# A change to a kernel

A Trainium2 kernel in raw Bass. Each change is traced through the code before it is run; then its result is given, and at the end why.

## The inputs

From the reference program:

~~~python
D_MODEL = 1024
BATCH = 1
SEQ = 128
DEPTH = 4
DEC_BATCH = 1
DEC_SEQ = 128
PAST_LEN = 128
GRID_W = 64
N_MIXERS = 3
N_POOL_LAYERS = (DEPTH + 2) // 3
N_ATTN_LAYERS = (DEPTH + 1) // 3
N_FOURIER_LAYERS = DEPTH // 3
POOL_WINDOWS = (2, 4, 8, 16)
POOL_GROUPS = 4
POOL_CH = D_MODEL // POOL_GROUPS
HEAD_DIM = 64
N_HEADS = D_MODEL // HEAD_DIM
WIN_ROWS = 8
WIN_COLS = 16
FOURIER_GROUPS = 4
N_EXPERTS = 16
N_EXPERT_GROUPS = 4
EXPERTS_PER_GROUP = N_EXPERTS // N_EXPERT_GROUPS
TOP_K = 2
D_EXPERT = 512
EPS = 1e-6
ATTN_SCALE = HEAD_DIM ** -0.5
kernel_name = 'hybrid_pool_natten_fourier_moe_dit_step'
_drawn_inputs = setup_inputs
def setup_inputs(seed: int = 0) -> dict:
    key = jax.random.key(seed)
    kk = jax.random.split(key, 24)
    D = D_MODEL
    def nrm(k, shape, s):
        return jax.random.normal(k, shape, jnp.float32) * s
    return {
        'x_prompt': nrm(kk[0], (BATCH, SEQ, D), 1.0),
        'x_sample': nrm(kk[1], (DEC_BATCH, DEC_SEQ, D), 1.0),
        'cache_k': nrm(kk[2], (DEC_BATCH, N_ATTN_LAYERS, PAST_LEN, N_HEADS, HEAD_DIM), 1.0),
        'cache_v': nrm(kk[3], (DEC_BATCH, N_ATTN_LAYERS, PAST_LEN, N_HEADS, HEAD_DIM), 1.0),
        'c': nrm(kk[4], (DEC_BATCH, D), 1.0),
        'c_ctx': nrm(kk[5], (D,), 1.0),
        'ada_w': nrm(kk[6], (DEPTH, D, 6 * D), 0.5 * D ** -0.5),
        'ada_b': nrm(kk[7], (DEPTH, 6 * D), 0.01),
        'norm1_g': 1.0 + nrm(kk[8], (DEPTH, D), 0.1),
        'norm2_g': 1.0 + nrm(kk[9], (DEPTH, D), 0.1),
        'pool_w': nrm(kk[10], (N_POOL_LAYERS, POOL_GROUPS, POOL_CH, POOL_CH), POOL_CH ** -0.5),
        'pool_scale': 1.0 + nrm(kk[11], (N_POOL_LAYERS, D), 0.1),
        'attn_wqkv': nrm(kk[12], (N_ATTN_LAYERS, D, 3 * D), D ** -0.5),
        'attn_wo': nrm(kk[13], (N_ATTN_LAYERS, D, D), D ** -0.5),
        'attn_rpb': nrm(kk[14], (N_ATTN_LAYERS, N_HEADS, 2 * WIN_ROWS - 1, 2 * WIN_COLS - 1), 0.1),
        'fourier_w': nrm(kk[15], (N_FOURIER_LAYERS, D, D), D ** -0.5),
        'router_w': nrm(kk[16], (D, N_EXPERTS), D ** -0.5),
        'router_b': nrm(kk[17], (N_EXPERTS,), 0.01),
        'moe_w_gate': nrm(kk[18], (DEPTH, N_EXPERTS, D, D_EXPERT), D ** -0.5),
        'moe_w_up': nrm(kk[19], (DEPTH, N_EXPERTS, D, D_EXPERT), D ** -0.5),
        'moe_w_down': nrm(kk[20], (DEPTH, N_EXPERTS, D_EXPERT, D), D_EXPERT ** -0.5),
        'final_norm_g': 1.0 + nrm(kk[21], (D,), 0.1),
    }
def setup_inputs(seed=0):
    import zlib
    import numpy as np
    out = dict(_drawn_inputs(seed))
    spreads = {}
    factors = {}
    for name, (base, spread) in spreads.items():
        noise = np.random.default_rng([zlib.crc32(name.encode()), seed]).standard_normal(out[name].shape)
        drawn = base * np.exp(spread * noise) if base else spread * noise
        out[name] = __import__('jax').numpy.asarray(drawn.astype(out[name].dtype))
    for name, factor in factors.items():
        out[name] = (out[name] * factor).astype(out[name].dtype)
    return out
~~~

## The kernel

This version passes the check below. Parts that the changes do not touch are left out, as marked.

~~~python
from contextlib import ExitStack
import numpy as np
import concourse.bass as bass
from concourse import mybir
F32 = mybir.dt.float32
F32R = mybir.dt.float32r
I32 = mybir.dt.int32
ALU = mybir.AluOpType
ACT = mybir.ActivationFunctionType
AX_X = mybir.AxisListType.X
P = 128
D = 1024
DB = D // P
SEQ = 128
NSEQ = 2
T = NSEQ * SEQ
DEPTH = 4
HEADS = 16
HD = 64
PAIRS = HEADS // 2
E = 16
GROUP = 4
NG = E // GROUP
F = 512
FB = F // P
SLOTS = 64
MAX_ROUNDS = T // SLOTS
EPS = 1e-6
SCALE = HD ** -0.5
GRID_W = 64
# ... lines 31 to 33 left out
HALF = D // 2
# ... lines 35 to 58 left out
LAYER_UNITS = NG * NU
PEELED = 3
EARLY = [{7: "rows"}] + [{1: "gates", 2: "turned", 7: "rows"}] * (DEPTH - 1)
LATE = [{44: "spare", 54: "channels", 64: "x"}] + [
    {34: "behind", 44: "spare", 54: "channels", 64: "x"}] * (DEPTH - 1)
SIDES = [{**EARLY[l], **LATE[l]} for l in range(DEPTH)]
SIDES_BEFORE = [sum(len(of) for of in SIDES[:l]) for l in range(DEPTH + 1)]
# ... lines 66 to 70 left out
for _l in range(DEPTH):
# ... lines 72 to 81 left out
for _l in range(DEPTH):
# ... lines 83 to 85 left out
B_GU, B_T, B_Y, B_G, B_ACC = 0, 1, 2, 3, 4
# ... lines 87 to 89 left out
ACTS = 3
GATES_W = 2 * GROUP
TURNED_W = SEQ + GATES_W
HT_BANKS = [[0, 1, 2, B_ACC + 2], [B_ACC, B_ACC + 1, B_ACC + 2, B_ACC + 3]]
# ... lines 94 to 100 stand in the diff
GROWN_BY = {3 * l + c: 2 * l + c for l in range(DEPTH) for c in (1, 2)}
C_IDENT, C_TRI, C_ONES, C_IOTA, C_SEL = 0, 128, 256, 384, 512
C_LIMITS, C_BEFORE, C_THRESH, C_PARTS, C_END = 1024, 1027, 1043, 1083, 1099
VALS = NSEQ * NG + NSEQ
def host_constants():
    i = np.arange(P)
    base = np.zeros((P, C_END), np.float32)
# ... lines 108 to 110 left out
    base[:, C_IOTA:C_IOTA + P] = (i % SLOTS)[None, :]
# ... lines 112 to 117 left out
    base[:, C_LIMITS:C_LIMITS + 3] = SLOTS * np.arange(1, 4)[None, :]
    j = np.arange(GROUP)
    base[:, C_BEFORE:C_BEFORE + 16] = (j[None, :] < j[:, None]).reshape(1, 16)
    base[:, C_THRESH:C_THRESH + 4 * VALS] = np.concatenate([np.tile(j - 1, NSEQ * NG), np.tile(j - 2, NSEQ)])[None, :]
# ... lines 122 to 141 left out
    both = np.concatenate([np.cos(wc), np.sin(wc)], axis=1) / 16.0
# ... lines 143 to 148 left out
def build(nc, x_prompt, x_sample, cache_k, cache_v, c, c_ctx, ada_w, ada_b, norm1_g, norm2_g, pool_w,
          pool_scale, attn_wqkv, attn_wo, attn_rpb, fourier_w, router_w, router_b, moe_w_gate, moe_w_up,
          moe_w_down, final_norm_g, k_base, k_pool, k_attn, k_four,
          y_prompt, y_sample, new_cache_k, new_cache_v):
    ctx = ExitStack()
    with ctx:
        def sb(name, shape, dt=F32, stack=ctx):
            return stack.enter_context(nc.sbuf_tensor(name, shape, dt))
        def sem(name):
            return ctx.enter_context(nc.semaphore(name))
        x = sb("x", [P, NSEQ, D])
        ring = sb("ring", [P, RING, UNIT])
        const = sb("const", [P, C_END])
        mods = sb("mods", [P, DEPTH, 6 * DB, NSEQ])
        amul = sb("amul", [P, DEPTH, 2, DB, NSEQ])
# ... lines 164 to 167 left out
        gb = sb("gb", [P, NSEQ, D])
        bias = gb.rearrange("p s (h k) -> p (s h) k", k=P)
        y = gb[:, 0, :].rearrange("p (s d) -> p s d", s=NSEQ)
        acts = gb[:, 1, 0:ACTS * FB * SLOTS].rearrange("p (a j c) -> p a j c", a=ACTS, j=FB)
        g2x = sb("g2x", [P, NSEQ, HALF])
# ... lines 173 to 177 left out
        ms = sb("ms", [P, NSEQ])
        rt = sb("rt", [P, NSEQ])
        rs = sb("rs", [P, NSEQ])
        newton = sb("newton", [P, NSEQ])
        posx = sb("posx", [P, MAX_ROUNDS * NG + 1, NSEQ, GROUP])
        gx = sb("gx", [P, NG, NSEQ, GROUP])
        rounds = sb("rounds", [P, DEPTH], I32)
        r_sc = sb("r_sc", [P, NSEQ, E])
        r_val = sb("r_val", [P, VALS, GROUP])
        r_ge = sb("r_ge", [P, VALS, 16])
        r_by = sb("r_by", [P, 2, VALS, GROUP])
        r_pair = r_by[:, :, :, :].rearrange("p i n e -> p (i n e)")[:, 0:NSEQ * NG * 6].rearrange("p (n i) -> p n i", i=6)
        mstat = r_ge[:, 0:2, 0:12].rearrange("p a (i n) -> p a i n", i=3)
        r_top = sb("r_top", [P, VALS, GROUP])
# ... lines 192 to 194 left out
        r_pm = sb("r_pm", [P, NSEQ, NG, GROUP])
        r_cnt = sb("r_cnt", [P, 8])
        gslot = sb("gslot", [P, GROUP])
        spare = sb("spare", [P, UNIT])
        gpair = sb("gpair", [P, GROUP, 2])
# ... lines 200 to 203 left out
        iota = const[:, C_IOTA:C_IOTA + SLOTS]
        limits = const[:, C_LIMITS:C_LIMITS + 3]
        before = const[:, C_BEFORE:C_BEFORE + 16]
        thresh = const[:, C_THRESH:C_THRESH + 4 * VALS].rearrange("p (n e) -> p n e", e=GROUP)
        parts = const[:, C_PARTS:C_PARTS + E]
        cond = vecs[:, 0:16]
        with ExitStack() as moe:
            hT = sb("hT", [P, DB, T], F32, moe)
            xh = sb("xh", [P, NSEQ, D], F32, moe)
            h_hi = sb("h_hi", [P, NSEQ, D], F32R, moe)
            h_lo = sb("h_lo", [P, NSEQ, D], F32R, moe)
            xg = sb("xg", [P, DB, GROUP, SLOTS], F32, moe)
            onehot = sb("onehot", [P, NSEQ, GROUP, P], F32R, moe)
            onehotT = sb("onehotT", [P, GROUP * NSEQ, TURNED_W], F32R, moe)
            gu = sb("gu", [P, FB, P], F32, moe)
            sg = sb("sg", [P, FB, SLOTS], F32, moe)
            sb("moe_end", [P, FB, SLOTS], F32, moe)
        with ExitStack() as moe2:
            sb("moe2_hT", [P, DB, T], F32, moe2)
            y_hi = sb("y_hi", [P, NSEQ, HALF], F32R, moe2)
            y_lo = sb("y_lo", [P, NSEQ, HALF], F32R, moe2)
# ... lines 225 to 251 left out
        with ExitStack() as last:
            sb("last_experts", [P, 13 * D + 64], F32, last)
            gain = sb("gain", [P, D], F32, last)
# ... lines 255 to 276 left out
        ps = ctx.enter_context(nc.psum_tensor("ps", [P, 8, 512], F32))
        bias_dram = nc.dram_tensor("bias_rows", [3, P, HEADS], F32, kind="Internal").ap()
# ... lines 279 to 302 left out
        s_sq = sem("s_sq")
        s_ms = sem("s_ms")
        s_rt = sem("s_rt")
        s_rs = sem("s_rs")
# ... lines 307 to 315 left out
        s_kc = sem("s_kc")
# ... lines 317 to 361 left out
        s_yf = sem("s_yf")
# ... lines 363 to 367 left out
        s_guc = sem("s_guc")
        s_turn = sem("s_turn")
        s_silu = sem("s_silu")
        s_prod = sem("s_prod")
# ... lines 372 to 377 stand in the diff
        Q0, K0, CK_TURNS, K_TURN0, V0, Q1A, Q1B, K1A, K1B, V1A, K_TURN1, V1B = 0, 2, 4, 6, 7, 9, 10, 11, 12, 13, 14, 15
        JOBS = "adad" + "aaa" + "ad" + "adad" + "aad"
        JOB_BANK = [0, 4, 5, 6, 7, 0, 4] + [5, 4] * 4 + [5]
        CLOSES = {Q0 + 1: 0, K0 + 1: 2, V0 + 1: 4, Q1B: 1, K1B: 3, V1B: 5}
# ... lines 382 to 384 left out
        SUM_BANKS = [0, 1, 2, B_ACC + 2]
        SPECTRUM_BANKS = [4, 5, 7, 6]
        COS, SIN = SEQ // 2 + 1, SEQ // 2 - 1
        SINES_AT = 2 * NSEQ * COS
# ... lines 389 to 392 left out
        def _(sp):
            def load(at, src):
                sp.dma_start(ring[:, at % RING, :], src).then_inc(s_slot[at % RING], 16)
            def load_wide(at, src):
                sp.dma_start(ring[:, at % RING, :].rearrange("p (b n) -> p b n", n=512), src).then_inc(s_slot[at % RING], 16)
            def room(at, l, base):
                if at >= RING:
                    sp.wait_ge(s_used, used(USE_OF[at - RING], l, base))
            def before_experts(l, base):
                for n, (kind, a, b) in enumerate(BEFORE_EXPERTS[l]):
# ... lines 403 to 407 left out
                    elif kind == "pool":
                        sp.dma_start(ring[:, at % RING, :].rearrange("p (g b d) -> p g b d", g=4, b=2),
# ... lines 410 to 416 left out
            def load_side(v, l):
                kind, e, h = GROUP_UNITS[v % NU]
                side = SIDES[l][v]
                sp.dma_start(sides[side], half(kind, l, v // NU * GROUP + e, h)).then_inc(s_side[side], 16)
            def load_late(l):
# ... lines 422 to 425 left out
                sp.wait_ge(s_lg, l + 1)
                load_side(7, l)
                sp.wait_ge(s_tok, 4 * (l + 1))
                load_side(at["channels"], l)
                sp.wait_ge(s_x_held, l + 1)
                load_side(at["x"], l)
            def first_round(l, base):
                n = 0
                for v in range(LAYER_UNITS):
                    if v in SIDES[l]:
                        continue
                    if n == AHEAD_OF_SIDES and l > 0:
                        sp.wait_ge(s_xr, 4 * (l + 1))
                        sp.wait_ge(s_kv, 32)
# ... lines 440 to 446 left out
                    load(at, half(kind, l, v // NU * GROUP + e, h))
                    n += 1
            def group(l, base, k):
                it = sp.snap(base + k)
                e0 = sp.snap((k & (NG - 1)) * GROUP)
                for v, (kind, e, h) in enumerate(GROUP_UNITS):
                    u = EXPERTS_AT[l] + v
                    sp.wait_ge(s_used, used(u - RING, l, it))
                    sp.sem_inc(s_issue, 1)
                    load(place(u + PEELED * NU, l), half(kind, l, e0 + e, h))
            base = 0
            for l in range(DEPTH):
                before_experts(l, base)
                first_round(l, base)
                sp.wait_ge(s_rounds, l + 1)
                n = sp.value_load(rounds[0:1, l:l + 1], min_val=1, max_val=MAX_ROUNDS)
                with sp.If(n > 1):
# ... lines 464 to 474 stand in the diff
            def ada_bias(t):
                if t >= 2:
                    pool.wait_ge(s_rows, t - 1)
# ... lines 478 to 495 left out
            pool.dma_start(kpool[:, :, :].rearrange("p g t -> p (g t)"), k_pool).then_inc(s_kc, 16)
# ... lines 497 to 507 left out
            for r in range(2):
                for kr in range(2):
                    src = bass.AP(tensor=bias_dram.tensor, offset=((kr - r + 1) * P + 1) * HEADS,
                                  ap=[[HEADS, GRID_W], [1, GRID_W * HEADS]])
                    pool.dma_start(braw[r * GRID_W:(r + 1) * GRID_W, kr, :, :].rearrange("p k h -> p (k h)"), src).then_inc(s_bias, 16)
# ... lines 513 to 521 left out
            pool.dma_start(kfour[:, :], k_four).then_inc(s_kc, 16)
# ... lines 523 to 526 left out
            pool.dma_start(kpool[:, :, :].rearrange("p g t -> p (g t)"), k_pool).then_inc(s_kc, 16)
            pool.wait_ge(s_behind, DEPTH - 1)
            pool.dma_start(gain[:, :], final_norm_g.partition_broadcast(P)).then_inc(s_kc, 16)
        @block.scalar
        def _(ac):
# ... lines 532 to 543 left out
            def square(src, s, i, at, wide):
                nc.scalar.activation(xh[:, s, at:at + wide], src, ACT.Square, accum_out=ssq[:, s, i:i + 1]).then_inc(s_sq, 1)
            def normed_rows(n, src):
                ac.wait_ge(s_ms, n + 1)
                nc.scalar.activation(rt[:, :], ms[:, :], ACT.Sqrt).then_inc(s_rt, 1)
                if n == 2 * DEPTH:
                    return
                ac.wait_ge(s_rs, n + 1)
                for r in range(2):
                    nc.scalar.activation(xh[:, 0, r * HALF:(r + 1) * HALF], src[r], ACT.Copy, scale=rs[:, 0:1]).then_inc(s_xha, 1)
            X_ROWS = [x[:, 0, r * HALF:(r + 1) * HALF] for r in range(2)]
            SUMS = [ps[:, B_ACC + r, :] for r in range(2)]
            def squares_of_sums(l, base):
                ac.wait_ge(s_cmb, base * 4)
                for r in range(2):
                    square(SUMS[r], 0, r, r * HALF, HALF)
                ac.wait_ge(s_xd, 2 * l - 1)
                square(x[:, 1, 0:HALF], 1, 0, 0, HALF)
            def new_rows():
                for r in range(2):
                    nc.scalar.activation(X_ROWS[r], SUMS[r], ACT.Copy).then_inc(s_xa, 1)
# ... lines 565 to 575 left out
            def first_gate_rows(l, s):
                for j in range(2):
                    ac.wait_ge(s_bc1, 4 * l + 2 * s + j + 1)
                    nc.scalar.activation(gb[:, s, j * HALF:(j + 1) * HALF], ps[:, GATE_BANKS[l][s][j], :],
                                         ACT.Copy).then_inc(s_gb, 1)
            def second_gate_row(l, s):
                ac.wait_ge(s_bc2, 2 * l + s + 1)
                for j in range(2):
                    part = slice(64 * j, 64 * (j + 1))
# ... lines 585 to 591 left out
            def mixer_pool(l):
                if l == 0:
                    for g in (0, 2):
                        ac.wait_ge(s_z, g + 1)
                        nc.scalar.activation(ztok[:, g, :, :].rearrange("p s n -> p (s n)"), ps[:, POOL_BANKS[g], :],
                                             ACT.Copy).then_inc(s_za, 1)
# ... lines 598 to 607 left out
            def attention(l, base):
                def empty(i, dst):
# ... lines 610 to 613 left out
                    nc.scalar.activation(dst, ps[:, JOB_BANK[i], :], ACT.Copy).then_inc(s_ja, 1)
# ... lines 615 to 626 left out
                def copy_turned(hp):
# ... lines 628 to 630 left out
                    nc.scalar.activation(pT[:, hp % 2, :, :], ps[:, 0:2, 0:3 * P], ACT.Copy).then_inc(s_pts, 1)
# ... lines 632 to 660 left out
            def token_sums(l):
                ac.wait_ge(s_mod, 3 * l + 1)
                for j in range(0, 4, 2):
                    ac.wait_ge(s_f1, j + 1)
                    for b in (2 * j, 2 * j + 1):
                        for s in range(NSEQ):
                            at = (b % 2) * T + s * SEQ
                            ins = nc.scalar.activation(fsum[:, b, s * SEQ:(s + 1) * SEQ], ps[:, SUM_BANKS[j], at:at + SEQ],
                                                       ACT.Copy, scale=amul[:, l, 0, b, s:s + 1])
                    ins.then_inc(s_f1a, 1)
            def fourier(l):
                for i in range(4):
                    ac.wait_ge(s_f2, i + 1)
                    bank = ps[:, SPECTRUM_BANKS[i], :]
                    nc.scalar.activation(fsine[:, i, :, 0:SIN], bank[:, SINES_AT:512].rearrange("p (c n) -> p c n", n=SIN),
                                         ACT.Copy).then_inc(s_f2a, 1)
                    first = bank[:, 0:SINES_AT].rearrange("p (c n) -> p c n", n=COS)
                    for c in range(2 * NSEQ):
                        g, s = 2 * (i // 2) + c // NSEQ, c % NSEQ
                        ends = fT[:, 2 * g + i % 2, s * SEQ:(s + 1) * SEQ].rearrange("p (e n) -> p e n", e=2)[:, :, 0]
                        ins = nc.scalar.activation(ends, first[:, c, 0:COS:COS - 1], ACT.Copy)
# ... lines 682 to 684 left out
            def router(l):
# ... lines 686 to 688 left out
                def high(i):
                    ac.wait_ge(s_tok, 4 * l + i + 1)
                    m = (i % 2) * 64
                    nc.scalar.activation(h_hi[:, i // 2, :].rearrange("p (b m) -> p b m", b=DB)[:, :, m:m + 64],
                                         ps[:, TOKEN_BANKS[i], :].rearrange("p (m b) -> p b m", b=DB), ACT.Copy).then_inc(s_thi, 1)
                high(0)
                ac.wait_ge(s_lg, l + 1)
                nc.scalar.activation(r_sc[:, :, :], ps[:, B_LOG, 0:2 * E].rearrange("p (s e) -> p s e", s=NSEQ),
                                     ACT.Sigmoid).then_inc(s_sig, 1)
# ... lines 698 to 704 stand in the diff
                for j in range(4):
                    ac.wait_ge(s_ga, it4 + (j + 1))
                    nc.scalar.activation(xg[:, 2 * j:2 * j + 2, :, :].rearrange("p b e s -> p (b e s)"),
                                         ps[:, (B_G, B_T)[j % 2], :], ACT.Copy).then_inc(s_xg, 1)
                def copy_gate_up(e):
                    ac.wait_ge(s_used, used(EXPERTS_AT[l] + AT_IN_GROUP[("up", e, 1)], l, it))
                    nc.scalar.activation(gu[:, :, :], ps[:, B_GU, :].rearrange("p (m j) -> p j m", j=FB),
                                         ACT.Copy).then_inc(s_guc, 1)
                def silu(e):
                    ac.wait_ge(s_turn, it4 + (e + 1))
                    nc.scalar.activation(sg[:, :, :], ps[:, B_T, :].rearrange("p (j c) -> p j c", c=P)[:, :, 0:SLOTS],
                                         ACT.Silu).then_inc(s_silu, 1)
                def high_y(e):
                    if e > 0 or not first:
                        ac.wait_ge(s_cmb, it4 + e)
                    for s in range(NSEQ):
                        ac.wait_ge(s_yf, it8 + (2 * e + s + 1))
                        nc.scalar.activation(y_hi[:, s, :], y[:, s, :], ACT.Copy).then_inc(s_yh, 1)
                copy_gate_up(0)
                for i in range(3):
                    n = min(3, GROUP * NSEQ - 3 * i)
                    ac.wait_ge(s_oht, it3 + (i + 1))
                    nc.scalar.activation(onehotT[:, 3 * i:3 * i + n, :].rearrange("p e t -> p (e t)"),
                                         ps[:, TURNED_BANKS[i], 0:n * TURNED_W], ACT.Copy).then_inc(s_ohs, 1)
                silu(0)
                copy_gate_up(1)
                high_y(0)
                silu(1)
                copy_gate_up(2)
# ... lines 734 to 741 stand in the diff
                    ac.wait_ge(s_x_in, 32)
                    for s in range(NSEQ):
                        square(x[:, s, :], s, 0, 0, D)
                    normed_rows(0, X_ROWS)
                else:
                    squares_of_sums(l, base)
                    normed_rows(2 * l, SUMS)
# ... lines 749 to 752 left out
                if l > 0:
                    new_rows()
# ... lines 755 to 760 left out
                normed_rows(2 * l + 1, X_ROWS)
                modulated(l, 1, 2 * l + 1)
                if KINDS[l] == 0:
                    for s in range(NSEQ):
                        second_gate_row(l, s)
                router(l)
# ... lines 767 to 778 stand in the diff
            def link(ins):
                links[0] += 1
                ins.then_inc(s_link, 1)
                v.wait_ge(s_link, links[0])
            v.wait_ge(s_vt, 1)
            v.tensor_copy(vecs[:, :], ps[:, 0, 0:80]).then_inc(s_vecs, 1)
            v.memset(posx[:, MAX_ROUNDS * NG, :, :], -1.0).then_inc(s_posx, 1)
            for s in range(NSEQ):
                v.tensor_copy(idg[:, s, 0:SEQ], ident).then_inc(s_idg, 1)
            v.memset(grow[:, :, :], 0.0).then_inc(s_y, 2 * GROUP)
            v.wait_ge(s_vecs, 1)
            def norm_chain(n):
                v.wait_ge(s_sq, SQUARES_BY[n])
# ... lines 792 to 795 left out
                v.tensor_scalar(ms[:, :], ss[:, :], 1.0 / D, EPS, ALU.mult, ALU.add).then_inc(s_ms, 1)
                v.wait_ge(s_rt, n + 1)
                link(v.reciprocal(rs[:, :], rt[:, :]))
                link(v.scalar_tensor_tensor(newton[:, :], rs[:, :], -0.5, rs[:, :], ALU.mult, ALU.mult))
                link(v.tensor_tensor(newton[:, :], newton[:, :], ms[:, :], ALU.mult))
                v.scalar_tensor_tensor(rs[:, :], newton[:, :], 1.5, rs[:, :], ALU.add, ALU.mult).then_inc(s_rs, 1)
                v.wait_ge(s_rs, n + 1)
            X_ROWS = [x[:, 1, r * HALF:(r + 1) * HALF] for r in range(2)]
            SUMS = [ps[:, B_ACC + 2 + r, :] for r in range(2)]
            def normed_rows():
                for r in range(2):
                    v.tensor_scalar(xh[:, 1, r * HALF:(r + 1) * HALF], X_ROWS[r], rs[:, 1:2], None, ALU.mult).then_inc(s_xhd, 1)
            def new_rows(l, base):
                v.wait_ge(s_cmb, base * 4)
                for r in range(2):
                    v.tensor_copy(X_ROWS[r], SUMS[r]).then_inc(s_xd, 1)
                v.wait_ge(s_xd, 2 * l)
                link(v.scalar_tensor_tensor(xh[:, 1, HALF:D], X_ROWS[1], 1.0, X_ROWS[1], ALU.mult, ALU.mult,
                                            accum_out=ssq[:, 1, 1:2]))
# ... lines 815 to 825 left out
            def ada_rows(t, l, base):
# ... lines 827 to 833 left out
                if cc == 1 and KINDS[of] == 0:
                    v.wait_ge(s_psr, 32 * (of // 3 + 1))
                    v.tensor_tensor(grow[half, of % 2, :], rows[half, :], psr[of][half, :], ALU.mult).then_inc(s_grow, 1)
# ... lines 837 to 843 left out
            def ada_mods(t):
# ... lines 845 to 850 left out
                else:
                    link(ins)
                    which = cc // 2
                    gain = vecs[:, 16 + which * 32 + of * DB:16 + which * 32 + (of + 1) * DB]
                    v.scalar_tensor_tensor(amul[:, of, which, :, :], mods[:, of, (1 + 3 * which) * DB:(2 + 3 * which) * DB, :], 1.0,
                                           gain.unsqueeze(2).to_broadcast([P, DB, NSEQ]), ALU.add, ALU.mult).then_inc(s_mod, 1)
# ... lines 857 to 859 left out
            def mixer_pool(l):
                if l > 0:
                    v.wait_ge(s_gb, 4 * (l + 1))
                    for g in range(4):
                        if g == 3:
                            v.wait_ge(s_used, used(UNIT_AT[("pool", 1, 0)], l, bases[l]))
                        else:
                            v.wait_ge(s_z, 3 + g + 1)
                        v.tensor_tensor(ztok[:, g, :, :], ps[:, POOL_BANKS[g], :].rearrange("p (s n) -> p s n", s=NSEQ),
                                        gb[:, :, g * 256:(g + 1) * 256], ALU.mult).then_inc(s_zd, 1)
# ... lines 870 to 872 left out
                v.wait_ge(s_used, used(UNIT_AT[("pool", 0, 0)], l, bases[l]))
                v.tensor_copy(ztok[:, 3, :, :].rearrange("p s n -> p (s n)"), ps[:, POOL_BANKS[3], :]).then_inc(s_zd, 1)
            def pool_added(l):
                j = l // 3
                v.wait_ge(s_gb, 4 * (l + 1))
                for g in range(4):
                    v.wait_ge(s_pm, 4 * j + g + 1)
                    cols = slice(g * 256, (g + 1) * 256)
# ... lines 881 to 883 left out
                    else:
                        v.tensor_tensor(x[:, :, cols], mixed, x[:, :, cols], ALU.add).then_inc(s_xr, 1)
            def projected(l, name, done_before, banks):
                for cc in range(2):
                    cols = slice(cc * HALF, (cc + 1) * HALF)
# ... lines 889 to 892 left out
                    v.wait_ge(s_used, used(UNIT_AT[(name, cc, 1)], l, bases[l]))
                    add_piece(ps[:, banks[2 * cc + 1], :], gb[:, 1, cols], x[:, 1, cols])
            def attention(l):
# ... lines 896 to 904 left out
                def bias_max(hp):
# ... lines 906 to 911 left out
                    v.tensor_scalar(mstat[:, par, 1, :], mstat[:, par, 0, :], -SCALE, None, ALU.mult).then_inc(s_max, 1)
# ... lines 913 to 927 left out
                for kr in range(2):
                    cols = slice(kr * GRID_W, (kr + 1) * GRID_W)
                    back = bass.AP(tensor=flat.tensor, offset=flat.offset + ((kr + 1) * GRID_W - 1) * HEADS,
                                   ap=[flat.ap[0], [1, HEADS], [-HEADS, GRID_W]])
                    v.scalar_tensor_tensor(bias[:, :, cols], back, 1.0 / SCALE, kattn[:, 0, cols].unsqueeze(1).to_broadcast([P, HEADS, GRID_W]),
                                           ALU.mult, ALU.add).then_inc(s_biased, 1)
# ... lines 934 to 971 left out
            def token_sums(l):
                v.wait_ge(s_mod, 3 * l + 1)
                for j in range(1, 4, 2):
# ... lines 975 to 983 left out
                    first = fsum[:, 2 * j - 2:2 * j + 2, :].rearrange("p b (s n) -> p b s n", s=NSEQ)[:, :, :, 0]
                    v.scalar_tensor_tensor(first, mods[:, l, 2 * j - 2:2 * j + 2, :], SEQ ** 0.5, first, ALU.mult, ALU.add).then_inc(s_f1s, 1)
# ... lines 986 to 1011 left out
            def router(l):
# ... lines 1013 to 1032 left out
                link(v.tensor_tensor(r_ge[:, :, :], r_ge[:, :, :], before.unsqueeze(1).to_broadcast([P, VALS, 16]), ALU.mult))
# ... lines 1034 to 1038 left out
                best = r_top[:, NSEQ * NG:VALS, :].rearrange("p s g -> p (s g)")
                v.tensor_tensor(mask.rearrange("p s (g e) -> p (s g) e", e=GROUP), r_top[:, 0:NSEQ * NG, :],
                                best.unsqueeze(2).to_broadcast([P, NSEQ * NG, GROUP]), ALU.mult).then_inc(s_mask, 1)
# ... lines 1042 to 1046 left out
                link(v.scalar_tensor_tensor(pm.rearrange("p s g e -> p s (g e)"),
                                            ps[:, B_LOG, 2 * E:4 * E].rearrange("p (s e) -> p s e", s=NSEQ),
                                            1.0, mask, ALU.add, ALU.mult))
                def places(r):
                    return v.tensor_scalar(posx[:, r * NG:(r + 1) * NG, :, :], pm.rearrange("p s g e -> p g s e"),
                                           -1.0 - SLOTS * r, None, ALU.add)
                link(places(0))
            def after_first_places(l):
                mask, sc, pm = r_mask[:, :, :], r_sc[:, :, :], r_pm[:, :, :, :]
                link(v.tensor_tensor(r_w[:, :, :], sc, mask, ALU.mult))
                link(v.tensor_reduce(r_den[:, :], r_w[:, :, :], AX_X, ALU.add))
                link(v.reciprocal(r_den[:, :], r_den[:, :]))
                for s in range(NSEQ):
                    ins = v.tensor_scalar(gx[:, :, s, :], r_w[:, s, :].rearrange("p (g e) -> p g e", g=NG),
                                          r_den[:, s:s + 1], None, ALU.mult)
                link(ins)
            def rounds_of(l):
                pm = r_pm[:, :, :, :]
                for r in range(1, MAX_ROUNDS):
                    v.tensor_scalar(posx[:, r * NG:(r + 1) * NG, :, :], pm.rearrange("p s g e -> p g s e"),
                                    -1.0 - SLOTS * r, None, ALU.add)
                link(v.tensor_reduce(r_cnt[:, 0:1], ps[:, B_LOG, 4 * E:5 * E], AX_X, ALU.max))
                link(v.tensor_tensor(r_cnt[:, 1:4], r_cnt[:, 0:1].to_broadcast([P, 3]), limits, ALU.is_gt))
                link(v.tensor_reduce(r_cnt[:, 4:5], r_cnt[:, 1:4], AX_X, ALU.add))
                v.tensor_scalar(rounds[:, l:l + 1], r_cnt[:, 4:5], 1.0, None, ALU.add).then_inc(s_rounds, 1)
                v.wait_ge(s_rounds, l + 1)
            bases = [0]
            for l in range(DEPTH):
                base = bases[l]
                if l == 0:
                    norm_chain(0)
                    normed_rows()
                    ada_rows(0, 0, 0)
                    ada_mods(0)
                else:
                    new_rows(l, base)
                    norm_chain(2 * l)
                    normed_rows()
# ... lines 1085 to 1109 left out
                normed_rows()
# ... lines 1111 to 1125 left out
                def onehots(group, count):
                    pos = posx[:, :, :, :].rearrange("p k s e -> p (k s e)")[:, bass.ds(group * 8, 8)]
                    v.tensor_tensor(onehot[:, :, :, 0:SLOTS].rearrange("p s e c -> p (s e) c"),
                                    iota.unsqueeze(1).to_broadcast([P, 8, SLOTS]),
                                    pos.unsqueeze(2).to_broadcast([P, 8, SLOTS]), ALU.is_equal).then_inc(s_oh, 1)
                    v.wait_ge(s_oh, count)
                def onehots_again(group):
                    pos = posx[:, :, :, :].rearrange("p k s e -> p (k s e)")[:, bass.ds(group * 8, 8)]
                    v.tensor_tensor(onehot[:, :, :, SLOTS:P].rearrange("p s e c -> p (s e) c"),
                                    iota.unsqueeze(1).to_broadcast([P, 8, SLOTS]),
                                    pos.unsqueeze(2).to_broadcast([P, 8, SLOTS]), ALU.is_equal).then_inc(s_oh2, 1)
                def gate_columns(group, count):
                    gate = gx[:, :, :, :].rearrange("p g s e -> p (g s e)")[:, bass.ds(group * 8, 8)].rearrange("p (s e) -> p s e", s=NSEQ)
                    cols = idg[:, :, SEQ:TURNED_W].rearrange("p s (e i) -> p s e i", i=2)
# ... lines 1140 to 1146 stand in the diff
                    def product(e):
                        v.wait_ge(s_silu, it4 + (e + 1))
                        v.tensor_tensor(acts[:, e % ACTS, :, :], sg[:, :, :],
                                        ps[:, B_T, :].rearrange("p (j c) -> p j c", c=P)[:, :, SLOTS:2 * SLOTS],
                                        ALU.mult).then_inc(s_prod, 1)
                    def output(e):
                        v.wait_ge(s_used, used(EXPERTS_AT[l] + AT_IN_GROUP[("dn", e, 1)], l, it))
                        v.wait_ge(s_y, it8 + (2 * GROUP + 2 * e))
                        for s in range(NSEQ):
                            v.scalar_tensor_tensor(y[:, s, :], ps[:, DOWN_BANKS[e % 2], :], gslot[:, e:e + 1], g2x[:, s, :],
                                                   ALU.mult, ALU.mult).then_inc(s_yf, 1)
                    def low_y(e):
                        if e > 0 or not first:
                            v.wait_ge(s_cmb, it4 + e)
                        for s in range(NSEQ):
                            v.wait_ge(s_yh, it8 + (2 * e + s + 1))
                            v.tensor_tensor(y_lo[:, s, :], y[:, s, :], y_hi[:, s, :].bitcast(F32), ALU.subtract).then_inc(s_y, 1)
                    v.wait_ge(s_ohs, it3 + 3)
                    flat = onehotT[:, :, :].rearrange("p e t -> p (e t)").bitcast(F32)
                    per = NSEQ * TURNED_W + 2
                    of = [bass.AP(tensor=flat.tensor, offset=flat.offset + s * TURNED_W + SEQ, ap=[flat.ap[0], [per, GROUP], [1, 2]])
                          for s in range(NSEQ)]
                    v.tensor_tensor(gpair[:, :, :], of[0], of[1], ALU.add).then_inc(s_gslot, 1)
                    v.wait_ge(s_gslot, it * 2 + 1)
                    v.tensor_tensor(gslot[:, :], gpair[:, :, 0], gpair[:, :, 1], ALU.add).then_inc(s_gslot, 1)
                    onehots(k_next, it + (l + 2))
                    onehots_again(k_next)
                    gate_columns(v.snap(k_next & (NG - 1)), it + (l + 2))
                    v.wait_ge(s_gslot, it * 2 + 2)
                    product(0)
                    output(0)
                    low_y(0)
                    product(1)
                    product(2)
                    output(1)
                    product(3)
# ... lines 1183 to 1189 stand in the diff
                after_first_places(l)
                gate_columns(0, base + (l + 1))
                rounds_of(l)
                if l == 0:
                    ada_begun(3, 0, 0)
# ... lines 1195 to 1212 stand in the diff
                return passed(place(u, l), l, base)
            def passed(at, l, base):
                pe.wait_ge(s_slot[at % RING], landed(at, l, base))
                return ring[:, at % RING, :]
            def ada(t, a, b, l, base):
                if a == 0 and t > 0:
                    pe.wait_ge(s_mod, t)
                for i in range(a, b):
                    w = unit(UNIT_AT[("ada", t, i)], l, base)
                    for j in range(4):
# ... lines 1223 to 1228 stand in the diff
            def keep_busy(n):
                for i in range(n):
                    pe.transpose(ps[:, 2, (i % 4) * P:(i % 4 + 1) * P], ident, ident)
# ... lines 1232 to 1305 left out
            def pool_tokens(l):
                j = l // 3
                pe.wait_ge(s_kc, 16 if j == 0 else 48)
# ... lines 1309 to 1335 left out
            def attention(l, base):
# ... lines 1337 to 1376 left out
                def scores(hp):
                    if hp >= 1:
                        pe.wait_ge(s_exp, 4 * hp)
                    for i, (q, keys) in enumerate(((qT[:, hp, 0:SEQ], kT[:, hp, 0:SEQ]), (qT[:, hp, SEQ:T], kT[:, hp, SEQ:T]),
                                                   (qT[:, hp, SEQ:T], ckT[:, hp, :]))):
                        for e in range(2):
                            part = slice(e * HD, (e + 1) * HD)
# ... lines 1384 to 1393 left out
                def attend(hp):
# ... lines 1395 to 1397 left out
                    for i, (at, values) in enumerate(((0, vtok[:, 0, :]), (SEQ, vtok[:, 1, :]), (SEQ, cv[:, :]))):
                        for e in range(2):
                            cols = slice((2 * hp + e) * HD, (2 * hp + e + 1) * HD)
# ... lines 1401 to 1477 left out
            def fourier(l, base):
                n = 2 * l
                pe.wait_ge(s_kc, 32)
# ... lines 1481 to 1566 left out
            for l in range(DEPTH):
# ... lines 1568 to 1610 left out
                def group(it, k):
                    first = k == 0
# ... lines 1613 to 1616 left out
                    def half(kind, e, h):
                        v = (PEELED if k is None else k) * NU + AT_IN_GROUP[(kind, e, h)]
                        u = EXPERTS_AT[l] + v
                        if k is None:
                            at = place(u, l)
                            pe.wait_ge(s_slot[at % RING], landed(at, l, it) - 32 * PEELED)
# ... lines 1623 to 1678 left out
                    def down(e):
# ... lines 1680 to 1684 left out
                        else:
                            pe.wait_ge(s_yf, it8 + 2 * (e - 1))
# ... lines 1687 to 1695 left out
                    def combine(e, it8, ago=0):
                        for s in range(NSEQ):
                            pe.wait_ge(s_y, it8 + (2 * GROUP * (1 - ago) + 2 * e + s + 1))
                            for of in (y_hi, y_lo):
                                for r in range(2):
                                    part = slice(r * SLOTS, (r + 1) * SLOTS)
                                    mm = pe.matmul(ps[:, B_ACC + 2 * s + r, :], onehotT[part, NSEQ * e + s, 0:SEQ],
                                                   of[part, s, :], start=False, stop=False, skip_group_check=True)
                        mm.then_inc(s_cmb, 1)
# ... lines 1705 to 1707 left out
                    if first:
                        gate_up(0, 0)
                    else:
                        combine(GROUP - 1, it8, 1)
                    gather(2)
                    gather(3)
                    if not first:
# ... lines 1715 to 1724 left out
                    combine(0, it8)
# ... lines 1726 to 1731 left out
                    combine(1, it8)
                    down(3)
                    combine(2, it8)
                    return combine
                combine = group(pe.snap(base + 0), 0)
                for k in range(1, PEELED):
                    combine = group(pe.snap(base + k), k)
                pe.wait_ge(s_rounds, l + 1)
# ... lines 1740 to 1750 stand in the diff
_INS = ["x_prompt", "x_sample", "cache_k", "cache_v", "c", "c_ctx", "ada_w", "ada_b", "norm1_g", "norm2_g", "pool_w",
        "pool_scale", "attn_wqkv", "attn_wo", "attn_rpb", "fourier_w", "router_w", "router_b", "moe_w_gate", "moe_w_up",
        "moe_w_down", "final_norm_g"]
_OUTS = [((1, 128, 1024), "float32"), ((1, 128, 1024), "float32"),
# ... lines 1755 to 1773 left out
~~~

## The check

Each version is built for the chip and then run in the instruction-level simulator with its race detector on. The run must end, and the outputs must be finite and agree with the reference within bounds. A version can fail by a data race, a semaphore race, a deadlock, NaN or inf, wrong values, a read of memory that it has not written, or a refusal by the build. The simulator fills memory that was never written with NaN and refuses most reads of bytes that still belong to an earlier tile.

## Change 1, to the kernel above

~~~diff
--- before.py
+++ after.py
@@ -94,7 +94,7 @@
 POOL_BANKS = [B_ACC + 3, B_ACC + 2, B_ACC, B_ACC + 1]
 B_PART, B_LOG, TOKEN_BANKS = 0, B_Y, [B_ACC, B_ACC + 1, B_ACC + 2, B_T]
 GATE_BANKS = [[(0, 1, 2, 2), (0, 1, 1, 1)], [(0, 1, 6, 7), (0, 1, 2, 7)], [(0, 1, 2, 3), (0, 1, 2, 7)], [(0, 1, 2, 2), (0, 1, 1, 1)]]
-SQUARES = [2, 8, 3, 4, 3, 4, 3, 8, 3]
+SQUARES = [2, 8, 3, 4, 3, 4, 3, 8, 4]
 SQUARES_BY = [sum(SQUARES[:n + 1]) for n in range(2 * DEPTH + 1)]
 PIECES = [1, 4, 2, 2, 2, 2, 2, 4, 2]
 TURNED_BEFORE = [n - (n > 4) for n in range(2 * DEPTH)]
@@ -372,6 +372,9 @@
         s_y = sem("s_y")
         s_cmb = sem("s_cmb")
         s_yo = sem("s_yo")
+        s_last = sem("s_last")
+        s_gained = sem("s_gained")
+        s_scaled = sem("s_scaled")
         s_out = sem("s_out")
         s_kv = sem("s_kv")
         N_VECTOR_LOADS = 5
@@ -464,11 +467,10 @@
                     with sp.Fori(NG, n * NG) as k:
                         group(l, base, k)
                 base = sp.snap(base + n * NG)
-            for s in range(NSEQ):
-                for r in range(2):
-                    sp.wait_ge(s_yo, 2 * s + r + 1)
-                    cols = slice(r * HALF, (r + 1) * HALF)
-                    sp.dma_start((y_prompt, y_sample)[s][0][:, cols], x[:, s, cols]).then_inc(s_out, 16)
+            for r in range(2):
+                sp.wait_ge(s_yo, r + 1)
+                cols = slice(r * HALF, (r + 1) * HALF)
+                sp.dma_start(y_sample[0][:, cols], x[:, 1, cols]).then_inc(s_out, 16)
             sp.wait_ge(s_out, 64)
         @block.gpsimd
         def _(pool):
@@ -698,7 +700,7 @@
                 for i in range(1, 4):
                     high(i)
                 nc.scalar.preload_act_table(ACT.Silu)
-            def group(l, it, first):
+            def group(l, it, first, last=False):
                 it4 = ac.snap(it * 4)
                 it8 = ac.snap(it * 8)
                 it3 = ac.snap(it * 3)
@@ -734,8 +736,23 @@
                 silu(2)
                 copy_gate_up(3)
                 silu(3)
-                for e in range(1, GROUP):
+                for e in range(1, GROUP - last):
                     high_y(e)
+            def last_rows():
+                ac.wait_ge(s_last, 1)
+                for r in range(2):
+                    square(SUMS[r], 0, r, r * HALF, HALF)
+                ac.wait_ge(s_last, 2)
+                for r in range(2):
+                    square(ps[:, B_ACC + 2 + r, :], 1, r, r * HALF, HALF)
+                normed_rows(2 * DEPTH, None)
+                ac.wait_ge(s_rs, 2 * DEPTH + 1)
+                for r in range(2):
+                    ac.wait_ge(s_gained, r + 1)
+                    nc.scalar.activation(X_ROWS[r], X_ROWS[r], ACT.Copy, scale=rs[:, 0:1]).then_inc(s_scaled, 1)
+                for r in range(2):
+                    ac.wait_ge(s_scaled, r + 1)
+                    ac.dma_start(y_prompt[0][:, r * HALF:(r + 1) * HALF], X_ROWS[r]).then_inc(s_out, 16)
             base = 0
             for l in range(DEPTH):
                 if l == 0:
@@ -767,12 +784,13 @@
                 group(l, ac.snap(base + 0), True)
                 ac.wait_ge(s_rounds, l + 1)
                 n = ac.value_load(rounds[0:1, l:l + 1], min_val=1, max_val=MAX_ROUNDS)
-                with ac.Fori(1, n * NG) as k:
+                with ac.Fori(1, n * NG - (l == DEPTH - 1)) as k:
                     group(l, ac.snap(base + k), False)
+                if l == DEPTH - 1:
+                    group(l, ac.snap(base + (n * NG - 1)), False, True)
                 base = ac.snap(base + n * NG)
                 nc.scalar.preload_act_table(ACT.Sqrt)
-            squares_of_sums(DEPTH, base)
-            normed_rows(2 * DEPTH, None)
+            last_rows()
         @block.vector
         def _(v):
             links = [0]
@@ -1140,7 +1158,7 @@
                     v.tensor_copy(cols[:, :, :, 0], gate).then_inc(s_idg, 1)
                     v.wait_ge(s_idg, count * 2 + (NSEQ - 1))
                     v.tensor_tensor(cols[:, :, :, 1], gate, cols[:, :, :, 0].bitcast(F32), ALU.subtract).then_inc(s_idg, 1)
-                def group(it, k_next, first):
+                def group(it, k_next, first, last=False):
                     it4 = v.snap(it * 4)
                     it8 = v.snap(it * 8)
                     it3 = v.snap(it * 3)
@@ -1183,7 +1201,8 @@
                     low_y(1)
                     for e in (2, 3):
                         output(e)
-                        low_y(e)
+                        if not (last and e == 3):
+                            low_y(e)
                 v.wait_ge(s_posx, 1)
                 onehots(0, base + (l + 1))
                 onehots_again(0)
@@ -1195,18 +1214,25 @@
                 v.wait_ge(s_g2x, 2 * (l + 1))
                 group(v.snap(base + 0), 1, True)
                 n = v.value_load(rounds[0:1, l:l + 1], min_val=1, max_val=MAX_ROUNDS)
-                with v.Fori(1, n * NG) as k:
+                with v.Fori(1, n * NG - (l == DEPTH - 1)) as k:
                     group(v.snap(base + k), v.snap(k + 1), False)
+                if l == DEPTH - 1:
+                    group(v.snap(base + (n * NG - 1)), v.snap(n * NG), False, True)
                 bases.append(v.snap(base + n * NG))
-            new_rows(DEPTH, bases[DEPTH])
+            def gained(s, r):
+                cols = slice(r * HALF, (r + 1) * HALF)
+                v.tensor_tensor(x[:, s, cols], ps[:, B_ACC + 2 * s + r, :], gain[:, cols], ALU.mult).then_inc(s_gained, 1)
+            v.wait_ge(s_kc, 64)
+            v.wait_ge(s_last, 1)
+            gained(0, 0)
+            gained(0, 1)
+            v.wait_ge(s_last, 2)
+            gained(1, 0)
             norm_chain(2 * DEPTH)
-            v.wait_ge(s_kc, 64)
-            for s in range(NSEQ):
-                for r in range(2):
-                    cols = slice(r * HALF, (r + 1) * HALF)
-                    src = ps[:, B_ACC + r, :] if s == 0 else x[:, s, cols]
-                    v.scalar_tensor_tensor(x[:, s, cols], src, rs[:, s:s + 1], gain[:, cols],
-                                           ALU.mult, ALU.mult).then_inc(s_yo, 1)
+            v.wait_ge(s_gained, 3)
+            v.tensor_scalar(x[:, 1, 0:HALF], x[:, 1, 0:HALF], rs[:, 1:2], None, ALU.mult).then_inc(s_yo, 1)
+            v.scalar_tensor_tensor(x[:, 1, HALF:D], ps[:, B_ACC + 3, :], rs[:, 1:2], gain[:, HALF:D],
+                                   ALU.mult, ALU.mult).then_inc(s_yo, 1)
         @block.tensor
         def _(pe):
             def unit(u, l, base):
@@ -1223,6 +1249,14 @@
                         mm = pe.matmul(ps[32 * j:32 * (j + 1), B_ADA, :], cact[:, i, :], w[:, j * 512:(j + 1) * 512],
                                        start=(i == 0 or (t, i) == (3, 4)), stop=(i == ADA_UNITS - 1 or (t, i) == (3, 3)))
                     mm.then_inc(s_used, 1)
+            def last_combine(before8):
+                for s in range(NSEQ):
+                    pe.wait_ge(s_yf, before8 + (2 * GROUP - 1 + s))
+                    for r in range(2):
+                        part = slice(r * SLOTS, (r + 1) * SLOTS)
+                        mm = pe.matmul(ps[:, B_ACC + 2 * s + r, :], onehotT[part, NSEQ * (GROUP - 1) + s, 0:SEQ].bitcast(F32),
+                                       y[part, s, :], start=False, stop=False, skip_group_check=True)
+                    mm.then_inc(s_last, 1)
             def fill(l, part, base):
                 t, ends = FILLS[l]
                 ada(t, ends[part], ends[part + 1], l, base)
@@ -1740,11 +1774,14 @@
                 n = pe.value_load(rounds[0:1, l:l + 1], min_val=1, max_val=MAX_ROUNDS)
                 with pe.Fori(PEELED, n * NG) as k:
                     combine = group(pe.snap(base + k), None)
+                before_last = pe.snap(base + (n * NG - 1))
                 base = pe.snap(base + n * NG)
                 if l + 1 < DEPTH:
                     fill(l + 1, 0, base)
-                combine(GROUP - 1, pe.snap(base * 8), 1)
-                if l + 1 < DEPTH:
+                if l == DEPTH - 1:
+                    last_combine(pe.snap(before_last * 8))
+                else:
+                    combine(GROUP - 1, pe.snap(base * 8), 1)
                     fill(l + 1, 1, base)
                     if l == 2:
                         keep_busy(14)
~~~

### Trace

**1. Hunks in order.**
- `SQUARES[8]` goes from 3 to 4, so `SQUARES_BY[8]`, the last `s_sq` wait, rises by one.
- `s_last`, `s_gained` and `s_scaled` are new.
- SP stores only `y_sample`, in two DMAs gated by `s_yo` 1 and 2.
- ACT `group` gains `last`, which drops `high_y(3)`. `last_rows` squares banks 4 to 7, scales row 0 and issues the `y_prompt` DMAs.
- The ACT and vector loops of the last layer end at `n*NG-1`, with one group after them.
- Vector `group` drops `low_y(3)` when `last`. `gained` writes `x` from PSUM times `gain`, and `new_rows(DEPTH)` is gone.
- PE gains `last_combine`, which reads `y` and `onehotT` as F32 into banks 4 to 7.

**2. Group loop trips.** Take `n=1`. ACT and vector run group 0, then `Fori(1, 3)` gives k=1,2, then the separate group has k=3. With `n=4`, k runs 1..14 and the extra one is 15. Other layers subtract `False`, which leaves `n*NG`. PE keeps its three peeled groups and `Fori(PEELED, n*NG)`. The group counts agree on all three engines. The vector's `k_next` is `n*NG`, at most 16; `posx` has 17 entries, so `bass.ds(128, 8)` stays inside.

**3. Do the skipped pieces starve a wait?** In the last group `s_y` lacks the two increments of `low_y(3)`. `output(3)` waits for `it8 + 8 + 6`, which `low_y(2)` gives. `combine(2, it8)` waits for at most `it8 + 8 + 4 + 2`, the same 14. `s_yh` lacks two, and its only printed waiter is `low_y`. `s_cmb` lacks one, and the printed final waiters, `squares_of_sums(DEPTH, base)` and `new_rows(DEPTH, ...)`, are removed. No printed wait needs a missing count.

**4. `last_combine` counts.** `before8 = 8*(base + n*NG - 1)` is the last group's `it8`. Waits are for `before8 + 7 + s`. `output(3)` makes its increments the 7th and 8th of that group, s=0 then s=1. Each `y[:, s, :]` is thus written before it is read, and no later `output` overwrites `y`.

**5. `last_combine` operands.** The stationary operand is `[64, 128]` of `onehotT`, bitcast F32R to F32; the moving operand is `[64, 512]` F32 from the same partitions. The output is 512 fp32, one bank. The halves r=0 and r=1 use different row strips but different banks, `B_ACC + 2*s + r`. `onehotT` is complete: vector waited `s_ohs >= it3 + 3` before the `output` that raises `s_yf`. The sum of `y_hi` and `y_lo` was `y`, so a direct F32 product with one-hot weights keeps the value.

**6. Does the square scratch hit live bytes?** In `moe`, `xh` starts after `hT`, at 2D elements, and runs to 4D. In `moe2`, `y_hi` is 2D..3D and `y_lo` 3D..4D, so `xh[:, 0]` is `y_hi` and `xh[:, 1]` is `y_lo`. The square of row 0 starts after `s_last` 1. All earlier combines are ahead of that matmul on PE, and the Trainium skill's tensor-engine page states that matmuls complete in program order. `last_combine` itself reads `y`, in `gb`. The vector's last `y_lo` write was awaited by PE through `s_y`. No overlap remains.

**7. `gain`.** The `moe` list adds to 2D+2D+2D+2D+2D+D+1088+512+256+256 = 13D+64, exactly `last_experts`, so `gain` lies beyond it. Four `s_kc` DMAs of 16 give 64, and `v.wait_ge(s_kc, 64)` now precedes the first `gained`.

**8. Squares count and pieces.** ACT makes 2+2 increments in `last_rows`, matching `SQUARES[8]=4`. It fills `ssq[:, s, 0:2]`; `PIECES[8]` is 2. The piece vector used to make in `new_rows` is now ACT's. The addition inside `norm_chain` is left out.

**9. Output chain.** Row 0: `gained` 1 and 2, then ACT waits `s_rs >= 9` and `s_gained >= r+1`, scales in place, waits on its own `s_scaled`, and starts the DMA. Row 1 first half: `gained(1,0)` is the third increment, and `v.wait_ge(s_gained, 3)` orders the in-place scale. The second half is taken from bank 7 after `norm_chain`. SP waits `s_out >= 64`: two DMAs from each of SP and ACT give 4×16. Each half of each row is stored once and holds sum × rs × gain.

**10. Which engines read the ACC banks, and when?** ACT does:

`ac.wait_ge(s_last, 1)`, then `square(SUMS[r], 0, r, r * HALF, HALF)`, with `SUMS = [ps[:, B_ACC + r, :] ...]`, so bank 4, then bank 5.

Vector does:

`v.wait_ge(s_last, 1)`, then `gained(0, 0)` and `gained(0, 1)`, each reading `ps[:, B_ACC + 2 * s + r, :]`, so bank 4, then bank 5.

Both engines are released by the same increment. Is there a wait between them? Before its four squares ACT waits only on `s_last`; `s_gained` is waited on later, after `s_rs`. Vector waits on `s_sq` only in `norm_chain`, after all three `gained`. Nothing orders `square(SUMS[0])` against `gained(0, 0)`.

**11. Is that harmless because both only read?** No. The Trainium skill's PSUM page says two different engines on one bank and quadrant at once raise `PSUM_COLLISION`, ScalarE-read with VectorE-read included, and colliding readers mostly get wrong data. All 128 partitions are read, so every quadrant is shared. Each access covers 512 columns, so the overlap is long. PE, still writing banks 6 and 7 for s=1, does not touch banks 4 and 5.

**12. The second release.** After `s_last` 2, ACT squares banks 6 and 7 while vector runs `gained(1, 0)` on bank 6. Again no wait lies between. Bank 7 is safe: vector reads it after `norm_chain`, which waits for all squares.

**13. What did the removed lines do here?** ACT read banks 4 and 5, `new_rows` had vector read banks 6 and 7, and vector's read of `B_ACC + r` followed `norm_chain`. That split kept the two engines on different banks; the change removes it without a wait.

**14. Weighing.** Counts, trips, aliasing and arithmetic close. The fault met first is the unordered ACT and vector access to bank 4, repeated for banks 5 and 6. If plain reads were not held against each other, no other printed fault would remain, so some chance of a pass stays. The forecast is a PSUM bank conflict reported as a race in the final rows.

Verdict before the run: it fails with a data race (chance of passing: 40 in 100).

### Result

The version failed with a data race.

~~~text
PsumBankConflict: PSUM bank conflict (core 0): Activation READ(ps) and the earlier DVE READ(ps) both use PSUM bank 4, partitions 0-31, and nothing orders them: the earlier instruction is DVE instruction #864 and engine Activation is only synchronized with DVE instructions through #862.
Prior Instruction I-6016 : DVE TensorTensor wait:S[s_last]>=1 out=[dt.float32@x_set:[[2048, 128], [1, 512]]] in=[dt.float32@ps_set+2048:[[4096, 128], [1, 512]], dt.float32@gain_set:[[1024, 128], [1, 512]]] op=AluOpType.mult  update:S[s_gained]++1
Current Instruction I-3980 : ACT Activation wait:S[s_last]>=1 out=[dt.float32@xh_set:[[2048, 128], [1, 512]], dt.float32@ssq_set:[[8, 128], [1, 1]]] in=[dt.float32@ps_set+2048:[[4096, 128], [1, 512]], 0, 1, 0] func=ActivationFunctionType.Square  update:S[s_sq]++1
~~~

## Why change 1 failed

Another version passed the same check. Against the failing version (the hunks that bear on the fault; 5 others are left out):

~~~diff
--- before.py
+++ after.py
@@ -1214,13 +1220,17 @@
                 v.wait_ge(s_g2x, 2 * (l + 1))
                 group(v.snap(base + 0), 1, True)
                 n = v.value_load(rounds[0:1, l:l + 1], min_val=1, max_val=MAX_ROUNDS)
-                with v.Fori(1, n * NG - (l == DEPTH - 1)) as k:
+                if l == DEPTH - 1:
+                    v.wait_ge(s_more, 1)
+                    more = v.value_load(rounds[0:1, DEPTH:DEPTH + 1], min_val=0, max_val=MAX_ROUNDS - 1)
+                with v.Fori(1, n * NG if l < DEPTH - 1 else more * NG + (NG - 1)) as k:
                     group(v.snap(base + k), v.snap(k + 1), False)
                 if l == DEPTH - 1:
-                    group(v.snap(base + (n * NG - 1)), v.snap(n * NG), False, True)
+                    group(v.snap(base + (more * NG + (NG - 1))), v.snap(n * NG), False, True)
                 bases.append(v.snap(base + n * NG))
             def gained(s, r):
                 cols = slice(r * HALF, (r + 1) * HALF)
+                v.wait_ge(s_sq, SQUARES_BY[2 * DEPTH - 1] + 2 * s + r + 1)
                 v.tensor_tensor(x[:, s, cols], ps[:, B_ACC + 2 * s + r, :], gain[:, cols], ALU.mult).then_inc(s_gained, 1)
             v.wait_ge(s_kc, 64)
             v.wait_ge(s_last, 1)
~~~

In `last_rows`, ACT does `ac.wait_ge(s_last, 1)` and then `square(SUMS[r], 0, r, r * HALF, HALF)`, which reads banks `B_ACC + r`: 4, then 5. Vector also does `v.wait_ge(s_last, 1)`, and `gained(0, 0)` reads `ps[:, B_ACC + 2 * s + r, :]`, bank 4 again.

One increment of `s_last` releases both. ACT waits on `s_gained` only after its squares, and the vector waits on `s_sq` only in `norm_chain`, after its three `gained`. The message names this pair: DVE `I-6016` and Activation `I-3980`, both reading bank 4, ACT synchronized only through DVE #862 while the multiply is #864.

The passing kernel kept the engines apart: ACT squared banks 4 and 5, `new_rows(DEPTH, bases[DEPTH])` read 6 and 7, and vector read `B_ACC + r` only after `norm_chain`.

The repair is `v.wait_ge(s_sq, SQUARES_BY[2 * DEPTH - 1] + 2 * s + r + 1)`. `SQUARES_BY[7]` is 35, so the three `gained` wait for 36, 37 and 38, each the square of its own bank. That cures banks 4, 5 and 6. Its `s_more` lines do not bear on the conflict.

A run on a chip would be at risk: the Trainium skill's PSUM page says ScalarE and VectorE reads of one bank and quadrant at once raise `PSUM_COLLISION` (status 1004), and colliding readers mostly get wrong data. The overlap itself is not run on a chip.

The trace in hindsight. Steps 10 and 11 decided it: one `s_last` increment releases ACT and vector onto bank 4, and reads against reads count as a collision. Recounted: 13D+64 for `gain`; 7 and 8 for `s_yf`; 14 for `s_y`; 64 for `s_kc` and `s_out`. The doubt in step 14, "If plain reads were not held against each other", is settled by the message. Banks 5 and 6 (steps 10 and 12) are not run; the passing version has neither, since its added wait covers them. Step 8 rested on the left-out addition in `norm_chain`.

To carry over. When a change lets ScalarE and VectorE both read matmul results straight from PSUM, list the banks each reads after the shared wait and find a wait between the two engines for every common bank, even if both only read.
